# A change to a kernel

A Trainium2 kernel in raw Bass. Each change is traced through the code before it is run; then its result is given, and at the end why.

## The inputs

From the reference program:

~~~python
D_MODEL = 1024
BATCH = 1
SEQ = 256
DEPTH = 2
MEM_LEN = 256
XA_HEADS = 4
XA_HEAD_DIM = D_MODEL // XA_HEADS
D_FF = 256 * ((8 * D_MODEL // 3 + 255) // 256)
BRANCH_W = D_MODEL // 2
S5_GROUP = 16
S5_GROUPS = BRANCH_W // S5_GROUP
S5_STATE = 64
LRU_HEADS = 8
LRU_HEAD_DIM = BRANCH_W // LRU_HEADS
LRU_CONV = 4
LRU_C = 8.0
RW_HEAD_DIM = 64
RW_HEADS = BRANCH_W // RW_HEAD_DIM
RW_DECAY_RANK = 64
RW_A_RANK = 64
RW_GATE_RANK = 128
RW_COLS = 3 * BRANCH_W + RW_DECAY_RANK + RW_A_RANK + RW_GATE_RANK
N_BRANCH = 3
IN_COLS = BRANCH_W + 2 * BRANCH_W + RW_COLS + N_BRANCH * D_MODEL
IN_SPLITS = [BRANCH_W, 2 * BRANCH_W, 3 * BRANCH_W, 3 * BRANCH_W + RW_COLS]
RW_SPLITS = [BRANCH_W, 2 * BRANCH_W, 3 * BRANCH_W, 3 * BRANCH_W + RW_DECAY_RANK,
             3 * BRANCH_W + RW_DECAY_RANK + RW_A_RANK]
ALPHA = (2 * DEPTH) ** 0.25
BETA = (8 * DEPTH) ** -0.25
LN_EPS = 1e-5
RW_GN_EPS = 64e-5
kernel_name = "hybrid_s5_rglru_rwkv7_deepnorm_trunk"
~~~

The reference program's inputs, by name, type and shape:

~~~text
x: float32 [1, 256, 1024]
mem: float32 [1, 256, 1024]
ffn1_wg: float32 [2, 1024, 2816]
ffn1_wu: float32 [2, 1024, 2816]
ffn1_wd: float32 [2, 2816, 1024]
ln1_g: float32 [2, 1024]
ln1_b: float32 [2, 1024]
w_in: float32 [2, 1024, 6400]
s5_lam_re: float32 [2, 32, 64]
s5_lam_im: float32 [2, 32, 64]
s5_log_dt: float32 [2, 32]
s5_b_re: float32 [2, 32, 64, 16]
s5_b_im: float32 [2, 32, 64, 16]
s5_c_re: float32 [2, 32, 16, 64]
s5_c_im: float32 [2, 32, 16, 64]
s5_d: float32 [2, 512]
s5_glu_w1: float32 [2, 512, 1024]
s5_glu_w2: float32 [2, 512, 1024]
lru_conv_w: float32 [2, 4, 512]
lru_conv_b: float32 [2, 512]
lru_wa: float32 [2, 8, 64, 64]
lru_ba: float32 [2, 512]
lru_wx: float32 [2, 8, 64, 64]
lru_bx: float32 [2, 512]
lru_lambda: float32 [2, 512]
lru_w_out: float32 [2, 512, 1024]
rw_mu: float32 [2, 1792]
rw_w0: float32 [2, 512]
rw_w_up: float32 [2, 64, 512]
rw_a0: float32 [2, 512]
rw_a_up: float32 [2, 64, 512]
rw_g_up: float32 [2, 128, 512]
rw_k_k: float32 [2, 512]
rw_k_a: float32 [2, 512]
rw_r_k: float32 [2, 8, 64]
rw_ln_g: float32 [2, 512]
rw_ln_b: float32 [2, 512]
rw_w_out: float32 [2, 512, 1024]
mix_w_out: float32 [2, 1024, 1024]
ln2_g: float32 [2, 1024]
ln2_b: float32 [2, 1024]
xa_wq: float32 [2, 1024, 1024]
xa_wkv: float32 [2, 1024, 2048]
xa_wo: float32 [2, 1024, 1024]
ln3_g: float32 [2, 1024]
ln3_b: float32 [2, 1024]
ffn2_wg: float32 [2, 1024, 2816]
ffn2_wu: float32 [2, 1024, 2816]
ffn2_wd: float32 [2, 2816, 1024]
ln4_g: float32 [2, 1024]
ln4_b: float32 [2, 1024]
~~~

## The kernel

This version passes the check below. Parts that the changes do not touch are left out, as marked.

~~~python
from contextlib import ExitStack
import concourse.bass as bass
import numpy as np
from concourse import mybir
ALU = mybir.AluOpType
ACT = mybir.ActivationFunctionType
AX = mybir.AxisListType
F32 = mybir.dt.float32
F32R = mybir.dt.float32r
P = 128
D = 1024
T = 256
M = 256
L = 2
# ... lines 15 to 18 left out
NW = W // P
NT = T // P
H = T // 2
NS = 16
C = 64
# ... lines 24 to 29 left out
ALPHA = (2 * L) ** 0.25
# ... lines 31 to 36 left out
EDEC = float(np.exp(-0.5))
# ... lines 38 to 51 left out
    at, where = start, {}
# ... lines 53 to 93 left out
def plan():
    zs = [("z", j) for j in (0, 1, 6, 7, 8, 9, 10, 11, 12, 2, 3, 4, 5)]
    mid = [("gate", j) for j in range(4)] + [("w1", 0), ("w2", 0), ("w1", 1), ("w2", 1)]
# ... lines 97 to 103 stand in the diff
            "lru": 2, "rw": 2, "k": 1, "v": 1, "q": 1, "attn": 1}
NOT_WEIGHTS = ("attn", "rowsT", "cT", "bT", "k0", "s5o", "memT")
PLAN = plan()
FFN_KINDS = "gud"
PIECES = [(kind, j, m) for kind, j in PLAN if kind not in NOT_WEIGHTS for m in range(2)]
INDEX = {x: n for n, x in enumerate(PIECES)}
PLAIN = ("w1", "w2", "lru", "rw")
POOL_LO = [("g0", 0, 0), ("g1", 0, 0), ("z", 0, 0)]
# ... lines 112 to 121 left out
ZORD = [x[1] for x in PLAN if x[0] == "z"]
def trunk(nc, io, consts, out):
    with ExitStack() as ctx:
# ... lines 125 to 135 left out
        def sem(name, n=None):
            s = nc.alloc_semaphore(name)
            per_layer[s.name] = n
            return s
        def at(s, n):
            return s, layer[0] * per_layer[s.name] + n
# ... lines 142 to 176 left out
        def pc(name, k=0, n=1):
            a = (PCOL_A if name in PCOL_A else PCOL_B)[name][0]
            return pcol[:, a + k:a + k + n]
        xtok = view(xtok_t, 0, NT, D)
# ... lines 181 to 217 left out
        yT = view(reg_z, 1024, NW, T)
# ... lines 219 to 222 left out
        sw, ra = view(work, 1024, NW, T), view(work, 4096, NW, T)
        dec, rk, eN, eC = (view(reg_r, 1024 * i, NW, T) for i in range(4))
        eP = view(work, 5120, NW, T)
        lora_in = view(work, 9216, 2, T)
        xc = h_ = view(work, 4096, NW, T)
        a_, th_, gi_ = (view(work, 6144 + 1024 * i, NW, T) for i in range(3))
# ... lines 229 to 231 left out
        S0 = [view(reg_a, 5376 + 256 * i, NW, C) for i in range(2)]
        lnbc = view(work, 0, 2, D)
# ... lines 234 to 267 left out
        kkn = small_cols("kkn", 2 * NT * NW)
        nmax, rsum, rinv = (small_cols(n, 2 * XH) for n in ("nmax", "rsum", "rinv"))
        assert used[0] <= 512
        banks = [ctx.enter_context(nc.psum_tensor(f"bank{b}", [P, 512], F32)) for b in range(4)]
        upper = ctx.enter_context(nc.psum_tensor("banks4to7", [P, 2048], F32))
        banks += [upper[:, 512 * b:512 * b + 512] for b in range(4)]
        def bank(b, *dims):
            names = "abcd"[:len(dims)]
            if len(dims) <= 1:
                return banks[b][:, :]
            return banks[b][:, :].rearrange(f"p ({' '.join(names)}) -> p {' '.join(names)}",
                                            **{x: d for x, d in zip(names[1:], dims[1:])})
        def rota(kind, j, b=0):
# ... lines 281 to 292 left out
        s_piece = sem("piece_multiplied", len(PIECES))
# ... lines 294 to 304 left out
        s_lnw = sem("ln_weights_loaded", 128)
# ... lines 306 to 317 left out
        s_lnxa = sem("ln_normalised_act", 8)
# ... lines 319 to 325 stand in the diff
        s_bcT = sem("bc_turned", 6)
# ... lines 327 to 339 left out
        s_lg = sem("lru_gates_product", 2)
# ... lines 341 to 346 stand in the diff
        s_lora_in = sem("rwkv_lora_input", 2)
# ... lines 348 to 351 left out
        s_ss = sem("rwkv_kk_sums", 1)
        s_nrm = sem("rwkv_kk_sums_read", 1)
# ... lines 354 to 356 left out
        s_dec = sem("rwkv_decay_sums", 1)
        s_exp = sem("rwkv_exponentials", 3)
        s_rk = sem("rwkv_rk", 1)
        s_rks = sem("rwkv_rk_scaled", 4)
# ... lines 361 to 386 left out
        s_y = sem("rwkv_y", 4)
        s_ye = sem("rwkv_y_evac", 8)
# ... lines 389 to 471 left out
        def number(kind, j, m, l=None):
# ... lines 473 to 481 left out
        def split_index(kind, j, m=1, ahead=0, l=None, further=True):
# ... lines 483 to 488 left out
        def done_chunk(eng, kind, j):
            eng.wait_ge(*at(s_piece, INDEX[(kind, j, 1)] + 1))
# ... lines 491 to 493 left out
            def mark(self, ins, s):
                ins.then_inc(s, 1)
                self.n[s.name] = self.n.get(s.name, 0) + 1
                return self.n[s.name]
            def then(self, ins, s=None):
                s = s or self.chain
                self.eng.wait_ge(s, self.mark(ins, s))
        block = ctx.enter_context(nc.Block())
        @block.sync
        def _(sp):
            sp.dma_start(cst[:, 0:P], consts[:, 0:P]).then_inc(s_pre, 16)
            for t in range(NT):
                sp.dma_start(xtok[:, t, :], io["x"][0, t * P:(t + 1) * P, :]).then_inc(s_prex[t], 16)
# ... lines 507 to 543 left out
            def piece(l, n):
                kind, j, m = PIECES[n]
                n += l * len(PIECES)
                if n >= RAW:
                    sp.wait_ge(s_piece, n - RAW + 1)
# ... lines 549 to 567 left out
            for t in range(NT):
                sp.wait_ge(s_last[t], 1)
                sp.dma_start(out[0, t * P:(t + 1) * P, :], xtok[:, t, :]).then_inc(s_out, 16)
            sp.wait_ge(s_out, 16 * NT)
        @block.tensor
        def _(pe):
            mm = nc.tensor.matmul
# ... lines 575 to 592 left out
            def half_chunk(kind, j, m, src, ready=None):
# ... lines 594 to 611 left out
                last.then_inc(s_piece, 1)
            def first_chunk(kind, j, n):
# ... lines 614 to 628 left out
                for m in range(2):
# ... lines 630 to 639 left out
                    last.then_inc(s_piece, 1)
# ... lines 641 to 643 left out
            def token_piece(kind, j, m, src, first):
# ... lines 645 to 649 left out
                last.then_inc(s_piece, 1)
# ... lines 651 to 655 left out
            def token_last(kind, j, src):
                ws = [take(kind, j, m) for m in range(2)]
                for t in range(NT):
                    for h in range(2):
                        for m, w in enumerate(ws):
                            last = mm3(banks[4 + 2 * t + h][:, :], [x[:, held(kind, j) + m, t * P:(t + 1) * P] for x in src],
                                       [x[:, 0, 512 * h:512 * (h + 1)] for x in w], False, m == 1)
                            if t == 1 and h == 1:
                                last.then_inc(s_piece, 1)
# ... lines 665 to 690 left out
            def ln_turn(n, between=None):
# ... lines 692 to 698 left out
                last.then_inc(s_lnT, 1)
# ... lines 700 to 702 left out
                for b in (2, 3, 0, 1):
# ... lines 704 to 706 left out
                    turn(1, 2 * b + 1).then_inc(s_lnT, 1)
# ... lines 708 to 732 left out
            for l in range(L):
# ... lines 734 to 738 left out
                def z_chunk():
                    if len(zq) == len(ZORD):
                        first_chunk("z", zq.pop(0), 0)
                    else:
                        by_channel("z", zq.pop(0), xT)
# ... lines 744 to 758 left out
                def s5_out(t):
# ... lines 760 to 770 left out
                    for q in range(4):
                        r = slice(32 * q, 32 * q + 32)
                        mm(o[r, 0, :], k0T[r, t, :], zu2[r, t, :, 0], start=True, stop=False, skip_group_check=True)
# ... lines 774 to 781 left out
                z_chunk()
                s5_k0()
# ... lines 784 to 794 stand in the diff
                while zq:
                    if len(zq) == 1:
                        pe.wait_ge(*at(s_fwd, 8))
                        pe.wait_ge(*at(s_lora_in, 2))
                        for t in range(NW):
                            last = mm(bank(4 + t // 2, 2, T)[:, t % 2, :], ups[0:C, t * P:(t + 1) * P],
                                      lora_in[0:C, 0, :], start=True, stop=True)
                        last.then_inc(s_lora, 1)
                        for t in range(NW):
                            last = mm(bank(6 + t // 2, 2, T)[:, t % 2, :], ups[C:P, t * P:(t + 1) * P],
# ... lines 805 to 816 left out
                last.then_inc(s_ss, 1)
# ... lines 818 to 832 left out
                pe.wait_ge(*at(s_rks, NW))
# ... lines 834 to 863 left out
                for g in range(4):
                    if g == 0:
                        pe.wait_ge(*at(s_lga, 8))
# ... lines 867 to 965 left out
                        solve_V(1)
# ... lines 967 to 974 stand in the diff
                        r = slice(C * par, C * par + C)
                        last = mm(banks[4 + par][r, t * C:(t + 1) * C], G[:, 2 * q + par, 0:C], SV[:, c, h, :],
                                  start=(t == 0), stop=(c == 0), skip_group_check=True)
                    if c >= 1:
                        pe.wait_ge(*at(s_S, c))
                        for h in range(8):
                            t, par = h // 2, h % 2
                            r = slice(C * par, C * par + C)
                            last = mm(banks[4 + par][r, t * C:(t + 1) * C], AR[r, t, c, 0, :], S0[c % 2][r, t, :],
# ... lines 984 to 987 left out
                    for h in range(8):
                        t, par = h // 2, h % 2
                        r = slice(C * par, C * par + C)
                        last = mm(banks[6 + par][0:C, 256 + t * C:256 + (t + 1) * C], X_[r, t * NC + c, :],
# ... lines 992 to 995 left out
                    if c < NC - 1:
                        for h in range(8):
                            t, par = h // 2, h % 2
                            r = slice(C * par, C * par + C)
# ... lines 1000 to 1017 stand in the diff
                for h in range(2):
                    last = mm(banks[4 + h][:, :], const("heads"), yT[:, 2 * h:2 * h + 2, :], start=True, stop=True)
# ... lines 1020 to 1028 left out
                def memory_values(j):
                    o = claim("v", j)
                    for m in range(2):
# ... lines 1032 to 1038 left out
                        last.then_inc(s_piece, 1)
# ... lines 1040 to 1114 left out
        def _(act):
            st = Steps(act, c_act)
            def f(o, i, func, **kw):
                return nc.scalar.activation(o, i, func, **kw)
            hi_at = [0]
            def hi_to(kind, j, m=1, ahead=0, l=None, further=True):
                while hi_at[0] <= split_index(kind, j, m, ahead, l, further):
                    i = hi_at[0]
                    if i >= SPLIT:
                        act.wait_ge(s_piece, SPLITS[i - SPLIT] + 1)
                    loaded(act, SPLITS[i])
                    st.mark(f(hi_flat(i), raw_flat(SPLITS[i]), ACT.Copy), s_hi)
                    hi_at[0] += 1
# ... lines 1128 to 1131 left out
            def ln(n):
                def affine(o, b):
                    for d in (2 * b, 2 * b + 1):
                        ins = f(o[:, d, :], bank(4 + b, 2, T)[:, d % 2, :], ACT.Identity, scale=pc(f"ln{n}_g", d),
                                bias=pc(f"ln{n}_b", d))
                    return ins
                for b in range(2):
                    act.wait_ge(*at(s_lnT, 5 * n + 4 + b))
                    st.mark(affine(xT[0], b), s_xha)
                for b in range(2):
                    st.mark(affine(xf, b), s_xTa)
# ... lines 1143 to 1162 left out
            for b in range(2):
                act.wait_ge(s_preT, 3 + b)
                f(xT[0][:, 2 * b:2 * b + 2, :], bank(4 + b, 2, T), ACT.Copy).then_inc(s_preA, 1)
            for l in range(L):
# ... lines 1167 to 1180 left out
                def prep_evac(kind, bs):
                    for b in bs:
# ... lines 1183 to 1186 left out
                        else:
                            ins = f(view(cT, 512 * b, 512), o, ACT.Copy, scale=-1.0 if b else 1.0)
                            if b == 0:
                                ins = f(cN[0].rearrange("p t c -> p (t c)"), o, ACT.Copy, scale=-1.0)
                        st.mark(ins, s_bce)
                steps = {2: [prep1], 4: [prep2, prep3], 5: [lambda: rotation(0, "u0", 5, 0)],
                         7: [lambda: rotation(1, "u0", 7, 0)], 9: [lambda: prep_evac("cT", (0, 1))]}
                for j in range(NF // 2):
                    if j in steps:
                        hi_to("g0", j)
                    for g in steps.get(j, ()):
                        g()
                    silu(0, j)
# ... lines 1200 to 1207 stand in the diff
                            .then_inc(s_lnw, 16)
                ln_weights(0)
                hi_to("z", ZORD[0], 0, further=False)
                normalise(0, 0)
                prep_evac("bT", (0, 1))
                hi_to("z", ZORD[0], further=False)
                normalise(0, 1)
                ln(0)
# ... lines 1216 to 1236 left out
                for g in range(2):
                    act.wait_ge(*at(s_lora, g + 1))
                    for t in range(NW):
                        st.mark(f((sw, ra)[g][:, t, :], bank(4 + 2 * g + t // 2, 2, T)[:, t % 2, :], ACT.Sigmoid,
                                  bias=pc("a0" if g else "w0", t)), s_lora_a)
                def gate_evac(j):
                    done_chunk(act, "gate", j)
                    if j >= 4:
                        act.wait_ge(*at(s_m, j - 3))
                    st.mark(f(gates[:, 2 * (j % 4):2 * (j % 4) + 2, :], bank(rota("gate", j), 2, T), ACT.Sigmoid),
                            s_gact)
# ... lines 1248 to 1275 stand in the diff
                act.wait_ge(*at(s_tok, 1))
                for b in range(2):
                    st.mark(f(BKtok[:, 4 * b:4 * b + 4, :], bank(4 + b, 4, P), ACT.Copy), s_toke)
                act.wait_ge(*at(s_tok, 2))
# ... lines 1280 to 1286 stand in the diff
                        st.mark(f((a_, gi_)[g][:, t, :], bank(4 + 2 * g + t // 2, 2, T)[:, t % 2, :], ACT.Sigmoid,
                                  bias=pc("bx" if g else "ba", t)), s_lga)
                act.wait_ge(*at(s_lga, 4))
                for t in range(NW):
                    st.mark(f(th_[:, t, :], a_[:, t, :], ACT.Tanh, scale=sp8[:, t:t + 1]), s_lth)
# ... lines 1292 to 1297 stand in the diff
                hi_to("gate", 5, 0)
                gate_evac(4)
                for i in range(5):
# ... lines 1301 to 1304 left out
                    if i == 4:
                        act.wait_ge(*at(s_V, 17))
                        st.mark(f(X_[:, 1::2, :], bank(7, 8, C), ACT.Copy), s_Va)
# ... lines 1308 to 1318 left out
                for c in range(NC):
                    hi_to("gate", 8 + c)
                    act.wait_ge(*at(s_Sa, c + 1))
                    for par in range(2):
                        ins = f(SV[0:C, c, par::2, :], bank(6 + par, 2, NW, C)[0:C, 1], ACT.Copy)
                    st.mark(ins, s_Sae)
                    hi_to("gate", 8 + c, ahead=1)
                    gate_evac(8 + c)
                    if c == 0:
                        done_chunk(act, "lru", 1)
                        act.dma_start(memtok, io["mem"][0].rearrange("(t p) d -> p t d", p=P)).then_inc(s_memld, 16)
# ... lines 1330 to 1336 stand in the diff
                    st.mark(f(memT[0][:, 2 * b:2 * b + 2, :], bank(rota("memT", 0, b), 2, M), ACT.Copy), s_memTe)
                def k_evac(j):
                    done_chunk(act, "k", j)
                    st.mark(f(kmT[:, 2 * j:2 * j + 2, :], bank(rota("k", j), 2, M), ACT.Copy), s_kv)
                def v_evac(j):
                    done_chunk(act, "v", j)
                    st.mark(f(vm[:, :, 256 * j:256 * j + 256], bank(rota("v", j), 2, 256), ACT.Copy), s_kv)
                def merged_hi(j):
                    act.wait_ge(*at(s_m, 8 + j + 1))
                    st.mark(f(merged_r[0][:, 2 * j:2 * j + 2, :], merged[:, 2 * j:2 * j + 2, :], ACT.Copy), s_mh)
# ... lines 1347 to 1365 left out
                merged_hi(3)
# ... lines 1367 to 1380 stand in the diff
                    act.wait_ge(*at(s_mx, h + 1))
                    for t in range(NT):
                        k = NT * h + t
                        ins = f(attn_p[:, h, t, :], banks[rota("attn", h)][:, t * M:(t + 1) * M], ACT.Exp, bias=nmax[:, k:k + 1],
                                scale=1.0 / 16.0, accum_out=rsum[:, k:k + 1])
                    st.mark(ins, s_ex2)
                def q_evac(j):
                    done_chunk(act, "q", j)
                    st.mark(f(qT[:, 2 * j:2 * j + 2, :], bank(rota("q", j), 2, T), ACT.Copy), s_q)
# ... lines 1390 to 1441 left out
        def _(dve):
            st = Steps(dve, c_dve)
            v = nc.vector
            tt, ts, stt = v.tensor_tensor, v.tensor_scalar, v.scalar_tensor_tensor
            lo_at = [0]
            def lo_to(kind, j, m=1, ahead=0, l=None, further=True):
                while lo_at[0] <= split_index(kind, j, m, ahead, l, further):
                    i = lo_at[0]
                    if LO_AT[SPLITS[i]][0] == "dve":
                        dve.wait_ge(s_hi, i + 1)
# ... lines 1452 to 1460 stand in the diff
                            dve.wait_ge(*at(s_acc, 3 * n + 2 * t + h + 1))
                        else:
                            done_chunk(dve, kind, j)
                        x = xtok[:, t, 512 * h:512 * h + 512]
                        ins = stt(x, banks[4 + 2 * t + h][:, :], scale, x, ALU.mult, ALU.add)
                        if h == 1:
                            st.then(ins, s_lny)
                        else:
                            st.then(ins)
# ... lines 1470 to 1475 stand in the diff
                if n == 3 and layer[0] == L - 1:
                    st.then(ts(xtok[:, 1, :], xtok[:, 1, :], mv[1][:, 0:1], rstd[1], ALU.subtract, ALU.mult))
                    return
                x = xtok[:, 1, 512:D]
                st.mark(ts(x, x, mv[1][:, 0:1], rstd[1], ALU.subtract, ALU.mult), s_lnx)
                def affine(o, b):
                    for d in (2 * b, 2 * b + 1):
                        ins = ts(o[:, d, :], bank(4 + b, 2, T)[:, d % 2, :], pc(f"ln{n}_g", d), pc(f"ln{n}_b", d),
                                 ALU.mult, ALU.add)
                    return ins
                for piece in between:
                    lo_to(*piece, further=False)
                for b in range(2, 4):
                    dve.wait_ge(*at(s_lnT, 5 * n + b))
                    st.mark(affine(xT[0], b), s_xhd)
                for piece in after:
                    lo_to(*piece, further=False)
                for b in range(2, 4):
                    sl = slice(2 * b, 2 * b + 2)
                    st.then(affine(xf, b))
                    st.mark(tt(xT[1][:, sl, :], xf[:, sl, :], xT[0][:, sl, :], ALU.subtract), s_xTd)
# ... lines 1497 to 1520 left out
            def prep_a():
                lre, lim, lam = pc("lam_re", 0, NS), pc("lam_im", 0, NS), pc("lam", 0, NW)
# ... lines 1523 to 1547 left out
            def prep_b():
                lre, lim = pc("lam_re", 0, NS), pc("lam_im", 0, NS)
# ... lines 1550 to 1552 left out
                st.then(ts(t2, t1, -2.0, 1.0, ALU.mult, ALU.add))
# ... lines 1554 to 1556 left out
                lo_to("u0", 5)
                st.then(tt(nim, rho, t1, ALU.mult))
                st.then(ts(lbr, nre, 1.0, None, ALU.add))
                st.then(tt(rho2, rho, rho, ALU.mult))
                st.then(tt(t1, lre, lre, ALU.mult))
# ... lines 1562 to 1568 stand in the diff
                st.then(tt(fr, t1, den, ALU.mult))
                st.then(tt(t1, nim, lre, ALU.mult))
                st.then(tt(t2, nre, lim, ALU.mult))
# ... lines 1572 to 1598 left out
            for l in range(L):
                layer[0] = l
                for j in range(NF // 2):
                    lo_to("g0", j, 0)
# ... lines 1603 to 1608 left out
                    if j in (5, 7):
                        rotation_combine((j - 5) // 2, ("g0", j), ("u0", j, 0))
# ... lines 1611 to 1616 stand in the diff
                    sl = slice(4 * t + b, 4 * t + b + 3, 2)
                    cs, sn = (x[:, sl, :].unsqueeze(2).to_broadcast([P, 2, 2, H]) for x in (cosT, sinT))
# ... lines 1619 to 1633 left out
                    lo_to(*piece)
# ... lines 1635 to 1639 left out
                def s5_skip(t):
                    dve.wait_ge(*at(s_y5, t + 1))
# ... lines 1642 to 1649 stand in the diff
                        s5_half(t, b, ("z", ZORD[2 + 2 * t + b]))
                def shift(a, n):
                    before = shifted[:, 0:n, :]
                    st.then(tt(before, zrw[:, a:a + n, 0:T], zrw[:, a:a + n, 1:T + 1], ALU.subtract))
                    for t in range(n):
                        ins = stt(zrw[:, a + t, 1:T + 1], before[:, t, :], pc("mu", a + t), zrw[:, a + t, 1:T + 1],
                                  ALU.mult, ALU.add)
                        st.then(ins, s_shift)
                def convolve(t):
                    st.then(ts(xc[:, t, :], lx[:, t, 0:T], pc("conv_w", t), pc("conv_b", t), ALU.mult, ALU.add))
# ... lines 1660 to 1675 left out
                for t in range(NW):
                    ins = ts(kk[:, t, :], zrw[:, 4 + t, 1:T + 1], pc("k_k", t), None, ALU.mult)
                st.then(ins, s_kk)
                lo_to("z", ZORD[12], 0)
                shift(0, 4)
                lo_to("z", ZORD[12])
                lo_to("gate", 0, 0, further=False)
                shift(8, 4)
                lo_to("gate", 0, further=False)
                s5_skip(NW - 1)
                r_, k_, v_ = (zrw[:, a:a + 4, 1:T + 1] for a in (0, 4, 8))
                dve.wait_ge(*at(s_lora_a, 4))
# ... lines 1688 to 1711 stand in the diff
                dve.wait_ge(*at(s_y5d, NW))
                for t in range(NW):
                    tt(BK[:, t, :, 0, :], ra[:, t, :].rearrange("p (c s) -> p c s", c=NC),
                       eN[:, t, :].rearrange("p (c s) -> p c s", c=NC), ALU.mult)
                    tt(BK[:, t, :, 1, :], k_[:, t, :].rearrange("p (c s) -> p c s", c=NC),
                       eN[:, t, :].rearrange("p (c s) -> p c s", c=NC), ALU.mult)
                dve.wait_ge(*at(s_exp, 2))
                for t in range(NW):
# ... lines 1720 to 1726 stand in the diff
                             eC[:, t, :].rearrange("p (c s) -> p c s", c=NC), ALU.mult)
                st.then(v.tensor_copy(pC, split(eC)[:, :, :, C - 1]), s_ops)
                lo_to("gate", 3, further=False)
# ... lines 1730 to 1736 left out
                def merge(k):
                    j, b = (k % 4) // 2, k % 2
                    sl = slice(2 * (k % 4), 2 * (k % 4) + 2)
                    tmp = (glu if k < 4 else mtmp)[:, 2 * b:2 * b + 2, :]
                    if k < 4:
                        dve.wait_ge(*at(s_gact, k + 1))
                        dve.wait_ge(*at(s_glu, k + 1))
                        done_chunk(dve, "w1", j)
                        st.then(tt(tmp, tmp, bank(rota("w1", j, b), 2, T), ALU.mult))
                        st.then(tt(merged[:, sl, :], tmp, gates[:, sl, :], ALU.mult), s_m)
                        return
                    kind = "lru" if k < 8 else "rw"
                    dve.wait_ge(*at(s_gact, k + 1))
                    done_chunk(dve, kind, j)
                    st.then(tt(tmp, gates[:, sl, :], bank(rota(kind, j, b), 2, T), ALU.mult))
                    st.then(tt(merged[:, sl, :], merged[:, sl, :], tmp, ALU.add), s_m)
# ... lines 1753 to 1760 left out
                merge(0)
                merge(1)
                G4 = G.rearrange("p (q h) s -> p q h s", h=2)
                def masked_G(g):
                    dve.wait_ge(*at(s_G, g + 1))
# ... lines 1766 to 1775 stand in the diff
                masked_G(3)
                def lru(t):
                    st.then(v.tensor_tensor_scan(h_[:, t, :], a_[:, t, :], gi_[:, t, :], 0.0, ALU.mult, ALU.add))
# ... lines 1779 to 1784 left out
                dve.wait_ge(*at(s_N, 1))
# ... lines 1786 to 1797 stand in the diff
                dve.wait_ge(*at(s_Nb, 6))
# ... lines 1799 to 1805 stand in the diff
                for i in range(5):
# ... lines 1807 to 1810 left out
                    if i < 3:
                        lo_to("gate", 5 + i, further=False)
# ... lines 1813 to 1815 left out
                    if i == 4:
                        dve.wait_ge(*at(s_V, 18))
                        st.mark(v.tensor_copy(X_[:, 0::2, :], bank(6, 8, C)), s_Vd)
                        for k in range(4, 8):
                            merge(k)
                        break
                    dve.wait_ge(*at(s_W, 2 * i + 2))
# ... lines 1823 to 1832 stand in the diff
                    dve.wait_ge(*at(s_U, c + 1))
# ... lines 1834 to 1836 left out
                    lo_to("gate", 8 + c, further=False)
                    if c < NC - 1:
                        dve.wait_ge(*at(s_Sn, c + 1))
                        pcb = pC[:, :, c:c + 1].to_broadcast([P, NW, C])
                        src, new = bank(7, 2, NW, C)[:, 0], S0[(c + 1) % 2]
                        if c:
                            st.then(tt(new, src, S0[c % 2], ALU.add))
# ... lines 1844 to 1876 left out
                merge(8)
                merge(9)
# ... lines 1879 to 1881 left out
                merge(10)
                merge(11)
                lo_to("mix", 0, 0)
                merged_lo(2)
# ... lines 1886 to 1892 stand in the diff
                    k = slice(NT * h, NT * h + NT)
                    st.then(v.tensor_reduce(nmax[:, k], bank(rota("attn", h), NT, M), AX.X, ALU.max))
                    st.then(ts(nmax[:, k], nmax[:, k], -1.0 / 16.0, None, ALU.mult), s_mx)
                def normalise(h):
# ... lines 1897 to 1899 left out
                    for t in range(NT):
                        ins = ts(attn_p[:, h, t, :], attn_p[:, h, t, :], rinv[:, NT * h + t:NT * h + t + 1], None,
# ... lines 1902 to 1934 left out
            dve.wait_ge(*at(s_lnw, 32 * 4))
            st.then(tt(xtok[:, 1, :], xtok[:, 1, :], lnbc[:, 0, :], ALU.mult))
            tt(xtok[:, 1, :], xtok[:, 1, :], lnbc[:, 1, :], ALU.add).then_inc(s_last[1], 1)
        @block.gpsimd
        def _(pool):
# ... lines 1940 to 1944 left out
            def ln(n, first=None):
                final = n == 3 and layer[0] == L - 1
                if first:
                    piece_lo(*first)
                for t in range(NT):
                    pool.wait_ge(*at(s_lnv, NT * n + t + 1))
                    st.then(tt(rstd[t], vare[t], NEG_HALF, ALU.pow), s_lnr)
                    st.mark(g.tensor_scalar(nbias[t], mv[t][:, 0:1], rstd[t], -1.0, ALU.mult, ALU.mult), s_lnb)
                pool.wait_ge(*at(s_lnw, 32 * (n + 1)))
                if final:
                    pool.wait_ge(*at(s_lnxa, NT * n + 1))
                    st.then(tt(xtok[:, 0, :], xtok[:, 0, :], lnbc[:, 0, :], ALU.mult))
                    tt(xtok[:, 0, :], xtok[:, 0, :], lnbc[:, 1, :], ALU.add).then_inc(s_last[0], 1)
                    return
                for b in range(2):
                    pool.wait_ge(*at(s_xTa, 2 * n + b + 1))
                    sl = slice(2 * b, 2 * b + 2)
# ... lines 1962 to 1968 stand in the diff
                n = number(kind, j, m, l)
# ... lines 1970 to 1977 left out
            piece_lo("g0", 0, 0, 0)
            for l in range(L):
# ... lines 1980 to 1983 left out
                g.tensor_copy(prow[r0:r0 + NS, 0, :].rearrange("s (g q) -> s g q", g=2),
                              dt_raw[r0:r0 + NS, :].unsqueeze(2).to_broadcast([NS, 2, 64])).then_inc(s_dtx, 1)
# ... lines 1986 to 2026 left out
                pool.wait_ge(*at(s_nrm, 1))
# ... lines 2028 to 2057 left out
~~~

## The check

Each version is built for the chip and then run in the instruction-level simulator with its race detector on. The run must end, and the outputs must be finite and agree with the reference within bounds. A version can fail by a data race, a semaphore race, a deadlock, NaN or inf, wrong values, a read of memory that it has not written, or a refusal by the build. The simulator fills memory that was never written with NaN and refuses most reads of bytes that still belong to an earlier tile.

## Change 1, to the kernel above

~~~diff
--- before.py
+++ after.py
@@ -97,7 +97,7 @@
     mid += [("gate", j) for j in range(4, 8)] + [("lru", 0), ("lru", 1)] + [("gate", j) for j in range(8, 12)]
     mid += [("memT", 0)] + [("k", j) for j in range(4)] + [("v", 0), ("rw", 0), ("rw", 1), ("v", 1)]
     mid += [("mix", j) for j in range(4)] + [("v", 2), ("v", 3)]
-    zs = [zs[0], ("k0", 0)] + zs[1:5] + [("s5o", 0)] + zs[5:7] + [("s5o", 1)] + zs[7:9] + [("s5o", 2)] + zs[9:] + [("s5o", 3)]
+    zs = [zs[0], ("k0", 0)] + zs[1:6] + [("s5o", 0)] + zs[6:8] + [("s5o", 1)] + zs[8:10] + [("s5o", 2)] + zs[10:] + [("s5o", 3)]
     out = ffn_items(0) + [("bT", 0)] + zs + mid + [("q", j) for j in range(4)] + [("attn", h) for h in range(XH)]
     return out + [("wo", j) for j in range(4)] + ffn_items(1)
 BANKS_OF = {"rowsT": 1, "memT": 4, "cT": 2, "bT": 4, "k0": 1, "s5o": 1, "g0": 1, "u0": 1, "g1": 1, "u1": 1, "z": 1, "gate": 1, "w1": 2, "w2": 2,
@@ -319,7 +319,8 @@
         s_lnT = sem("ln_turned", 20)
         s_xTa = sem("xT_from_act", 8)
         s_xTd = sem("xT_from_dve", 8)
-        s_xg = sem("x_tok_gain_applied", 16)
+        s_xg = sem("x_tok_gain_applied", 14)
+        s_xgd = sem("x_tok_scaled_by_dve", 2)
         s_p1 = sem("prep_dve", 4)
         s_p2 = sem("prep_act", 6)
         s_p3 = sem("prep_pool", 6)
@@ -341,6 +342,7 @@
         s_lga = sem("lru_gates_act", 12)
         s_lth = sem("lru_tanh", 4)
         s_lq = sem("lru_square", 1)
+        s_gx = sem("lru_input_gated", 1)
         s_lm = sem("lru_multiplier", 1)
         s_yl = sem("lru_y", 4)
         s_shift = sem("rwkv_shifted", 14)
@@ -784,11 +786,12 @@
                 z_chunk()
                 s5_in(0)
                 for step in (("in", 1), None, ("out", 0), ("in", 2), None, ("out", 1), ("in", 3), None, ("out", 2), None):
-                    if step is None or step[0] == "in" and step[1] == 1:
+                    if step is None or step == ("in", 1):
+                        z_chunk()
                         z_chunk()
                     if step is None:
-                        z_chunk()
-                    elif step[0] == "in":
+                        continue
+                    if step[0] == "in":
                         s5_in(step[1])
                     else:
                         s5_out(step[1])
@@ -967,8 +970,6 @@
                 pe.wait_ge(*at(s_Va, 9))
                 pe.wait_ge(*at(s_Vd, 9))
                 for c in range(NC):
-                    if c >= 1:
-                        pe.wait_ge(*at(s_ye, 2 * c))
                     for h in range(8):
                         t, par = h // 2, h % 2
                         q = t * NC + c
@@ -1000,18 +1001,20 @@
                             last = mm(banks[7][r, t * C:(t + 1) * C], BKtok[:, t * NC + c, C * par:C * par + C],
                                       SV[:, c, h, :], start=True, stop=True)
                         last.then_inc(s_Sn, 1)
+                    if c >= 1:
+                        pe.wait_ge(*at(s_ye, 2 * c))
                     for h in range(8):
                         t, par = h // 2, h % 2
                         q = t * NC + c
                         r = slice(C * par, C * par + C)
-                        o = banks[4 + par][r, 256 + t * C:256 + (t + 1) * C]
+                        o = banks[5 - par][r, 256 + t * C:256 + (t + 1) * C]
                         last = mm(o, SV[:, c, h, :], G[:, 2 * q + par, C:P], start=(t == 0), stop=(c == 0),
                                   skip_group_check=True)
                     if c >= 1:
                         for h in range(8):
                             t, par = h // 2, h % 2
                             r = slice(C * par, C * par + C)
-                            last = mm(banks[4 + par][r, 256 + t * C:256 + (t + 1) * C], S0[c % 2][r, t, :],
+                            last = mm(banks[5 - par][r, 256 + t * C:256 + (t + 1) * C], S0[c % 2][r, t, :],
                                       AR[r, t, c, 1, :], start=False, stop=True, skip_group_check=True)
                     last.then_inc(s_y, 1)
                 pe.wait_ge(*at(s_ye, 2 * NC))
@@ -1200,8 +1203,9 @@
                     hidden_hi(0, j)
                 def ln_weights(n):
                     if n or layer[0]:
-                        act.wait_ge(*at(s_xg, 2 * NT * n))
+                        act.wait_ge(*at(s_xg, max(4 * n - 2, 0)))
                     if n == 1:
+                        act.wait_ge(*at(s_xgd, 2))
                         act.wait_ge(*at(s_yrw, 1))
                     for k, x in enumerate("gb"):
                         act.dma_start(lnbc[:, k, :], io[f"ln{n + 1}_{x}"][l].unsqueeze(0).to_broadcast([P, D]))\
@@ -1248,28 +1252,26 @@
                 hi_to("gate", 1, 0)
                 gate_evac(0)
                 hi_to("gate", 2, 0)
-                gate_evac(1)
+                act.wait_ge(*at(s_rk, 1))
+                for t in range(NW):
+                    st.mark(f(rk[:, t, :], rk[:, t, :], ACT.Copy, scale=pc("r_k", t)), s_rks)
+                act.wait_ge(*at(s_dec, 1))
+                st.mark(f(eN, dec, ACT.Exp, scale=EDEC), s_exp)
+                st.mark(f(eP, sw, ACT.Exp, scale=-EDEC), s_exp)
+                st.mark(f(eC, dec, ACT.Exp, scale=-EDEC), s_exp)
                 act.wait_ge(*at(s_lora, 3))
                 for h in range(2):
                     st.mark(f(gRW[:, 2 * h:2 * h + 2, :], bank(6 + h, 2, T), ACT.Copy), s_lora_a)
                 hi_to("gate", 2)
-                act.wait_ge(*at(s_dec, 1))
-                st.mark(f(eN, dec, ACT.Exp, scale=EDEC), s_exp)
-                st.mark(f(eP, sw, ACT.Exp, scale=-EDEC), s_exp)
-                st.mark(f(eC, dec, ACT.Exp, scale=-EDEC), s_exp)
                 hi_to("gate", 3, 0)
-                act.wait_ge(*at(s_rk, 1))
-                for t in range(NW):
-                    st.mark(f(rk[:, t, :], rk[:, t, :], ACT.Copy, scale=pc("r_k", t)), s_rks)
-                hi_to("gate", 3)
                 for t in range(NW):
                     act.wait_ge(*at(s_y5d, t + 1))
                     st.mark(f(zu[:, t, :], zu[:, t, :], ACT.Gelu_apprx_tanh), s_ys5)
-                gate_evac(2)
-                gate_evac(3)
+                for j in range(1, 4):
+                    gate_evac(j)
                 def glu_sigmoid(j):
-                    done_chunk(act, "w2", j)
                     for b in range(2):
+                        act.wait_ge(*at(s_piece, INDEX[("w2", j, b)] + 1))
                         if j:
                             act.wait_ge(*at(s_m, b + 1))
                         st.mark(f(glu[:, 2 * b:2 * b + 2, :], bank(rota("w2", j, b), 2, T), ACT.Sigmoid), s_glu)
@@ -1280,7 +1282,7 @@
                 for b in range(2):
                     st.mark(f(SV[C:P, :, 2 * b:2 * b + 2, :], bank(4 + b, 4, 2, C)[C:P], ACT.Copy), s_toke)
                 glu_sigmoid(0)
-                hi_to("gate", 4, 0)
+                hi_to("gate", 4, 0, further=False)
                 for g in range(2):
                     act.wait_ge(*at(s_lg, g + 1))
                     for t in range(NW):
@@ -1292,6 +1294,7 @@
                 act.wait_ge(*at(s_lth, 4))
                 for t in range(NW):
                     st.mark(f(a_[:, t, :], a_[:, t, :], ACT.Exp, scale=sp8n[:, t:t + 1]), s_lga)
+                hi_to("gate", 4)
                 act.wait_ge(*at(s_lq, 1))
                 st.mark(f(th_, th_, ACT.Sqrt), s_lm)
                 glu_sigmoid(1)
@@ -1330,7 +1333,7 @@
                     act.wait_ge(*at(s_y, c + 1))
                     for par in range(2):
                         r = slice(C * par, C * par + C)
-                        st.mark(f(yT[r, :, C * c:C * c + C], bank(4 + par, 2, NW, C)[r, 1], ACT.Copy), s_ye)
+                        st.mark(f(yT[r, :, C * c:C * c + C], bank(5 - par, 2, NW, C)[r, 1], ACT.Copy), s_ye)
                 hi_to("k", 0)
                 for b in range(4):
                     act.wait_ge(*at(s_memT, b + 1))
@@ -1367,14 +1370,14 @@
                 hi_to("mix", 0)
                 v_evac(1)
                 hi_to("v", 2, 0, further=False)
+                hi_to("v", 2, 1, further=False)
+                hi_to("v", 3, 0, further=False)
                 normalise(1, 0)
-                hi_to("v", 2, 1, further=False)
+                hi_to("v", 3, 1, further=False)
                 normalise(1, 1)
-                hi_to("v", 3, 0, further=False)
                 v_evac(2)
-                hi_to("v", 3, 1, further=False)
+                hi_to("q", 0, 0, further=False)
                 ln(1)
-                hi_to("q", 0, 0)
                 v_evac(3)
                 hi_to("q", 0)
                 def softmax_exp(h):
@@ -1452,9 +1455,9 @@
                         n = SPLITS[i]
                         st.mark(tt(lo_flat(n), raw_flat(n), hi_flat(i), ALU.subtract), s_lo["dve"])
                     lo_at[0] += 1
-            def ln(n, kind, j, scale, after, within=(), between=()):
+            def ln(n, kind, j, scale, after, within=(), between=(), halfway=()):
                 if n or layer[0]:
-                    dve.wait_ge(*at(s_xg, 2 * NT * n))
+                    dve.wait_ge(*at(s_xg, max(4 * n - 2, 0)))
                 for t in range(NT):
                     for h in range(2):
                         if t == 0 or h == 0:
@@ -1470,6 +1473,9 @@
                         st.then(v.bn_stats(stats[t][:, 6 * h:6 * h + 6], x))
                     st.then(v.bn_aggr(mv[t], stats[t]))
                     st.mark(ts(vare[t], mv[t][:, 1:2], LNE, None, ALU.add), s_lnv)
+                    if t == 0:
+                        for piece in halfway:
+                            lo_to(*piece, further=False)
                 for piece in within:
                     lo_to(*piece, further=False)
                 dve.wait_ge(*at(s_lnr, NT * n + NT))
@@ -1562,7 +1568,8 @@
                 st.then(tt(t2, lim, lim, ALU.mult))
                 st.then(tt(den, t1, t2, ALU.add))
                 st.then(v.reciprocal(den, den))
-                lo_to("u0", 5, 1, 1)
+            def prep_c():
+                lre, lim = pc("lam_re", 0, NS), pc("lam_im", 0, NS)
                 st.then(tt(t1, nre, lre, ALU.mult))
                 st.then(tt(t2, nim, lim, ALU.mult))
                 st.then(tt(t1, t1, t2, ALU.add))
@@ -1611,6 +1618,9 @@
                     if j == 5:
                         prep_b()
                     hidden(0, j)
+                    if j == 5:
+                        lo_to("g0", 6, 0)
+                        prep_c()
                 lo_to("d0", NF // 2 - 1, further=False)
                 ln(0, "d0", NF // 2 - 1, 0.5 / ALPHA, [("z", ZORD[0])])
                 def s5_half(t, b, piece):
@@ -1642,8 +1652,13 @@
                     u = zu2[:, t].rearrange("p k j -> p j k")
                     y = banks[rota("s5o", t)][:, 0:T].rearrange("p (j k) -> p j k", j=2)
                     st.then(stt(u, u, pc("s5_d", t), y, ALU.mult, ALU.add), s_y5d)
+                lo_to("z", ZORD[1], further=False)
+                dve.wait_ge(*at(s_lnw, 32))
+                dve.wait_ge(*at(s_lnT, 5))
+                st.then(tt(xtok[:, 1, :], xtok[:, 1, :], lnbc[:, 0, :], ALU.mult), s_xgd)
+                st.then(tt(xtok[:, 1, :], xtok[:, 1, :], lnbc[:, 1, :], ALU.add), s_xgd)
                 lo_to("z", ZORD[1])
-                dve.wait_ge(*at(s_xg, 2 * NT))
+                dve.wait_ge(*at(s_xg, 2))
                 for t in range(NW):
                     for b in range(2):
                         lo_to("z", ZORD[2 + 2 * t + b], 0)
@@ -1688,24 +1703,25 @@
                 for t in range(NW):
                     ins = v.tensor_tensor_scan(dec[:, t, :], const("reset"), sw[:, t, :], 0.0, ALU.mult, ALU.add)
                 st.then(ins)
+                lo_to("gate", 1, 0, further=False)
                 st.then(tt(sw, dec, sw, ALU.subtract), s_dec)
-                lo_to("gate", 1, 0, further=False)
                 dve.wait_ge(*at(s_lora_a, 8))
                 for t in range(NW):
                     ins = ts(rk[:, t, :], ra[:, t, :], pc("k_a", t), omka[:, t:t + 1], ALU.mult, ALU.add)
                 st.then(ins)
+                dve.wait_ge(*at(s_ss, 1))
+                st.mark(ts(kkn, banks[4][:, 0:2 * NT * NW], 1e-12, None, ALU.add), s_nrm)
                 st.then(tt(k_, k_, rk, ALU.mult))
                 st.then(tt(rk, r_, k_, ALU.mult), s_rk)
                 lo_to("gate", 1, further=False)
-                dve.wait_ge(*at(s_ss, 1))
-                st.mark(ts(kkn, banks[4][:, 0:2 * NT * NW], 1e-12, None, ALU.add), s_nrm)
                 lo_to("gate", 2, 0, further=False)
+                lo_to("gate", 2, further=False)
                 dve.wait_ge(*at(s_kkb, 1))
                 for h in range(2):
                     ins = tt(kk[:, 2 * h:2 * h + 2, :], kk[:, 2 * h:2 * h + 2, :], bank(4 + h, 2, T), ALU.mult)
                 st.then(ins, s_kkn)
                 st.then(stt(ra, kk, -1.0, ra, ALU.mult, ALU.mult))
-                lo_to("gate", 2, further=False)
+                lo_to("gate", 3, 0, further=False)
                 def split(x):
                     return x.rearrange("p t (c s) -> p t c s", c=NC)
                 dve.wait_ge(*at(s_exp, 1))
@@ -1720,7 +1736,6 @@
                     ins = tt(AR[:, t, :, 0, :], kk[:, t, :].rearrange("p (c s) -> p c s", c=NC),
                              eP[:, t, :].rearrange("p (c s) -> p c s", c=NC), ALU.mult)
                 st.then(ins)
-                lo_to("gate", 3, 0, further=False)
                 dve.wait_ge(*at(s_exp, 3))
                 for t in range(NW):
                     ins = tt(AR[:, t, :, 1, :], r_[:, t, :].rearrange("p (c s) -> p c s", c=NC),
@@ -1766,10 +1781,12 @@
                     for par in range(2):
                         st.mark(tt(G4[:, 4 * g:4 * g + 4, par, :], bank(4 + 2 * (g % 2) + par, 4, P),
                                    const("maskG").unsqueeze(1).to_broadcast([P, 4, P]), ALU.mult), s_Ge)
+                dve.wait_ge(*at(s_lga, 8))
+                st.mark(tt(gi_, gi_, xc, ALU.mult), s_gx)
                 masked_G(0)
                 masked_G(1)
                 dve.wait_ge(*at(s_lga, 12))
-                st.then(tt(gi_, gi_, xc, ALU.mult))
+                dve.wait_ge(*at(s_gx, 1))
                 st.then(tt(h_, a_, a_, ALU.mult))
                 st.then(stt(th_, h_, 1.0, th_, ALU.add, ALU.mult), s_lq)
                 masked_G(2)
@@ -1786,12 +1803,13 @@
                 for par in range(2):
                     st.mark(tt(V_[:, par], bank(4 + par, 8, C),
                                const("off1T").unsqueeze(1).to_broadcast([P, NQ // 2, C]), ALU.mult), s_Nb)
+                merge(2)
                 for par in range(2):
                     dve.wait_ge(*at(s_N, 2 + par))
                     st.mark(tt(M_[C * par:C * par + C], *masked("strictT", par), ALU.mult), s_Nb)
                 lo_to("gate", 4, 0, further=False)
-                merge(2)
                 lo_to("gate", 4, further=False)
+                merge(3)
                 for par in range(2):
                     dve.wait_ge(*at(s_N, 4 + par))
                     st.mark(tt(W_[C * par:C * par + C], *masked("off1", par), ALU.mult), s_Nb)
@@ -1799,7 +1817,6 @@
                 st.then(tt(W_, W_, eye, ALU.add), s_Wi)
                 V16 = V_.rearrange("p a k c -> p (a k) c")
                 st.then(tt(V16, V16, eye, ALU.add), s_Vi)
-                merge(3)
                 lo_to("gate", 5, 0, further=False)
                 dve.wait_ge(*at(s_lm, 1))
                 st.then(tt(gi_, gi_, th_, ALU.mult))
@@ -1823,10 +1840,10 @@
                     st.mark(v.tensor_copy(W_[:, 0::2, :], bank(6, 8, C)), s_Wd)
                     dve.wait_ge(*at(s_V, 4 * i + 2))
                     st.mark(v.tensor_copy(V_[C:P, 0], bank(5, 8, C)[C:P]), s_Vd)
+                    if i < 2:
+                        lo_to("gate", 6 + i, 0, further=False)
                     dve.wait_ge(*at(s_V, 4 * i + 4))
                     st.mark(v.tensor_copy(V_[C:P, 1], bank(7, 8, C)[C:P]), s_Vd)
-                    if i < 2:
-                        lo_to("gate", 6 + i, 0, further=False)
                     if i == 3:
                         lo_to("gate", 8, further=False)
                 for c in range(NC):
@@ -1886,7 +1903,7 @@
                 lo_to("mix", 0)
                 merged_lo(3)
                 lo_to("v", 2, 0, further=False)
-                ln(1, "mix", 3, 1.0 / ALPHA, [("v", 3)], [("v", 2)], [("v", 3, 0)])
+                ln(1, "mix", 3, 1.0 / ALPHA, [("q", 0, 0)], [("v", 3, 0)], [("v", 3)], [("v", 2)])
                 lo_to("q", 0)
                 def score_max(h):
                     dve.wait_ge(*at(s_sc, h + 1))
@@ -1962,7 +1979,7 @@
                     st.mark(tt(xT[1][:, sl, :], xf[:, sl, :], xT[0][:, sl, :], ALU.subtract), s_xTp)
                 pool.wait_ge(*at(s_xTd, 2 * n + 2))
                 pool.wait_ge(*at(s_lnT, 5 * n + 5))
-                for t in range(NT):
+                for t in range(NT if n else 1):
                     st.then(tt(xtok[:, t, :], xtok[:, t, :], lnbc[:, 0, :], ALU.mult), s_xg)
                     st.then(tt(xtok[:, t, :], xtok[:, t, :], lnbc[:, 1, :], ALU.add), s_xg)
             def piece_lo(kind, j, m, l=None):
~~~

### Trace

1. Hunks, in order.
- Plan: `s5o` items 0, 1 and 2 move one z later.
- `s_xg` 16→14 per layer; new `s_xgd` (2) and `s_gx` (1).
- PE: z chunks regrouped around `s5_in`/`s5_out`. The `s_ye` wait moves down, and y goes to `banks[5 - par]`.
- ACT: `ln_weights` waits; rk scaling and exps before `s_lora` 3; `gate_evac` 1..3 grouped; `hi_to("gate", 3)` removed; `glu_sigmoid` waits per half; y read from `5 - par`; v/q splits moved.
- DVE: `halfway`; `prep_c`; token 1 gain and bias of ln 0; `s_nrm` earlier; `gi_` product earlier; merges and splits moved.
- Pool: one token for n = 0.

2. Plan against PE. The plan places 6 z before `s5o` 0, then 8, 10 and 13. On PE, two initial calls, two at `("in", 1)` and two at the first None give 6 before out 0. The next None gives 8 before out 1, the next 10 before out 2, and the last 12. `while zq` does the thirteenth with `len(zq) == 1`, so the lora block still runs. Orders agree and the total number of claims is unchanged.

3. Can the z order block DVE? ZORD[2] and [3] are split within t = 0, which needs input 0. PE then issues input 1 before ZORD[4] and [5]; input 2 precedes [6],[7], and input 3 precedes [8],[9]. No half requires an input that PE issues after the chunk being split. With four rotating banks, as the deferral suggests, the bank of `s5o` 0 returns at z 8, formerly z 7: a looser demand on `s5_skip(0)`. Input 3 is issued before z 8. No cycle appears.

4. Count of `s_xg`. Pool gives 2 for n = 0, then 4 each for n = 1, 2, 3: 14. Waits `max(4 * n - 2, 0)` are 0, 2, 6, 10, exactly the totals before each ln. In layer 1, n = 0 waits 14, all of layer 0. The last ln of the last layer returns early, with no later wait. DVE waits `at(s_xg, 2)`, reachable.

5. Who orders the new `xtok[:, 1, :]` writes? Before them DVE waits `s_lnw` 32 (both DMAs) and `s_lnT` 5, after every turn that reads xtok. ACT's normalisation of its half precedes the turns. Pool touches only `t = 0`. Both writes chain by `st.then` on `s_xgd`, ending at 2. The next overwrite of `lnbc` waits for `s_xg` 2 and `s_xgd` 2. That also prevents later DMA increments from satisfying the earlier `s_lnw` wait.

6. `lnbc` covers work 0..2047 and `sw` starts at 1024. Could a later writer catch DVE still reading? DVE completes both reads before any `s5_half`. ACT writes `sw` after `s_lora`, which PE raises after `s_fwd` 8. Left-out Pool and ACT lines decide nothing more here; the printed path is ordered.

7. y banks. U with par 0 writes bank 4, partitions 0-63, columns 0-255; par 1 writes bank 5, partitions 64-127. y with par 0 now writes bank 5, partitions 0-63, columns 256-511; par 1 writes bank 4, partitions 64-127. At c = 1, U writes while ACT may still read y of c = 0, since the wait moved. In bank 4 U uses quadrants 0,1 and ACT quadrants 2,3; bank 5 is the mirror. The Trainium skill's PSUM page says different quadrants of one bank may be accessed at once, and that `first_mm` clears only the quadrants written. So neither collision nor lost bits.

8. y(c) itself waits `s_ye` 2c: 2, 4, 6 for c = 1, 2, 3, matching two marks per trip. ACT reads `bank(5 - par, ...)[r, 1]`, the same place. Both passes of y use `5 - par`; t = 0 starts, so later t find cleared bits. At c = 0, bank 4's upper half is newly written, after `s_Va` 9 and `s_Vd` 9. The final `banks[4 + h]` product waits 2 * NC.

9. S0 lost a wait too? DVE overwrites `S0[(c + 1) % 2]` after `s_Sn` c+1, which PE issues behind y(c-1). The skill states that matmuls complete in program order, so that reader is finished. SV has its own c index.

10. ACT reorder. It waits `s_rk`, whose DVE path needs `s_lora_a` 8 (already given), `s_ss` and the split of gate 1; none needs the moved exps. `eP` fills work 5120..6143 before `s_lora` 3. Could PE still read s5 data there? `s_rk` now follows DVE's `s_ss` wait, and PE raises `s_ss` after the z/s5 work. `s_dec` protects the exp inputs.

11. Does `gate_evac(3)` ever get its second half? `hi_to("gate", 3)` is gone; `hi_to("gate", 3, 0)` remains with `further` at its default True. The body of `split_index` is left out. The argument name, and the now explicit `further=False` on gate 4 followed by a new `hi_to("gate", 4)`, fit a default reaching one split beyond, giving (3, 1). If it did not, PE and ACT would block. This remains an uncertainty, not a fault shown.

12. Deferring `gate_evac(1)`: gates 0..3 occupy four banks and gate 0 is evacuated early. The Gelus need only `s_y5d`, which precedes this DVE section. The w1 product needs those Gelus anyway.

13. `glu_sigmoid` reads bank b after piece (w2, j, b). The body of `half_chunk` is left out; two banks per w2 chunk and two halves fit one bank per half.

14. `gi_` product: DVE waits `s_lga` 8, which PE also needs before G. `xc` aliases `h_`, yet `h_` is written after `s_gx` 1. ACT's tanh and exp touch `th_` and `a_` only.

15. `prep_c` redefines `lre` and `lim`; `t1`, `t2`, `den` persist. It runs after `hidden(0, 5)`. Signals from `prep_b` could not have been needed by ACT's j = 4 step, since that would already have blocked. The ln 1 splits follow ACT's new order: v 2 and (v,3,0) before normalise 0, (v,3,1) before normalise 1, (q,0,0) before the affine.

16. Weighing: no printed line gives a certain fault. The riskiest new access is U beside ACT's y read, closed by opposite quadrants through `banks[5 - par]` and by `s_ye` 2c before y. Residual risk is a deadlock through the split look-ahead, or an early w2 bank read. The forecast is a pass.

Verdict before the run: it passes the check (chance of passing: 80 in 100).

### Result

The version passed the check. It also gave the right result on a Trainium2 chip.

## Why change 1 passed

A near version failed with a data race:

~~~text
PsumBankConflict: PSUM bank conflict (core 0): Activation READ(banks4to7) and the earlier PE WRITE(banks4to7) both use PSUM bank 4, partitions 0-31, and nothing orders them: the earlier instruction is PE instruction #3463 and engine Activation is only synchronized with PE instructions through #3456.
Prior Instruction I-4873 :  PE Matmult out=[dt.float32@banks4to7_set+192:[[2048, 64], [1, 64]]] in=[dt.float32@region_r_56_set+7040:[[8192, 128], [1, 64]], dt.float32@region_r_56_set+3328:[[8192, 128], [1, 64]]] start_tensor_calc=False stop_tensor_calc=False tile_size=(128, 64) tile_position=(0, 0) 
[cut]
~~~

From that version to this one:

~~~diff
--- before.py
+++ after.py
@@ -1008,5 +1008,5 @@
                         q = t * NC + c
                         r = slice(C * par, C * par + C)
-                        o = banks[4 + par][r, 256 + t * C:256 + (t + 1) * C]
+                        o = banks[5 - par][r, 256 + t * C:256 + (t + 1) * C]
                         last = mm(o, SV[:, c, h, :], G[:, 2 * q + par, C:P], start=(t == 0), stop=(c == 0),
                                   skip_group_check=True)
@@ -1015,5 +1015,5 @@
                             t, par = h // 2, h % 2
                             r = slice(C * par, C * par + C)
-                            last = mm(banks[4 + par][r, 256 + t * C:256 + (t + 1) * C], S0[c % 2][r, t, :],
+                            last = mm(banks[5 - par][r, 256 + t * C:256 + (t + 1) * C], S0[c % 2][r, t, :],
                                       AR[r, t, c, 1, :], start=False, stop=True, skip_group_check=True)
                     last.then_inc(s_y, 1)
@@ -1334,5 +1334,5 @@
                     for par in range(2):
                         r = slice(C * par, C * par + C)
-                        st.mark(f(yT[r, :, C * c:C * c + C], bank(4 + par, 2, NW, C)[r, 1], ACT.Copy), s_ye)
+                        st.mark(f(yT[r, :, C * c:C * c + C], bank(5 - par, 2, NW, C)[r, 1], ACT.Copy), s_ye)
                 hi_to("k", 0)
                 for b in range(4):
~~~

Letting U of chunk c issue before `pe.wait_ge(*at(s_ye, 2 * c))` lets PE write a PSUM bank that ACT may still be reading for y of chunk c-1. The line that keeps this legal is `o = banks[5 - par][r, 256 + t * C:256 + (t + 1) * C]`, with the same `5 - par` in the accumulating product and in ACT's copy. U with par 0 writes bank 4, partitions 0-63. y with par 0 now uses bank 5, partitions 0-63. ACT's reads in bank 4 are then on partitions 64-127, and bank 5 is the mirror.

The near version kept `4 + par`. Its message names an ACT read and a PE write on bank 4, partitions 0-31. The write is at `banks4to7` +192, 64 columns wide, with K = 128 and with start and stop both False. That fits the first pass of U at c >= 1 with t = 3, par 0, whose columns are 192-255. Its number, #3463, is seven past #3456. That fits U's seventh matmul directly behind the last y product that ACT waited for.

The deciding rule, that different column ranges do not help but different quadrants do, is in the PSUM page of the Trainium skill. The message applies it by bank and partitions. Before the change, the `s_ye` wait ahead of U protected the `4 + par` layout.

The trace in hindsight. The forecast was right. Step 7 decided it: it put U and ACT's y read in opposite quadrants of each bank, and the near version's message names exactly the pair that this separates. Step 8 closed y itself with `s_ye` 2, 4, 6.



Step 3 rested on a guess about the bank rotation, step 11 on the left-out `split_index`, steps 12 and 13 on left-out bank rotation and `half_chunk`. Step 15 did not test whether ACT's rotation at j = 5 needs `prep_c`. The pass settles the doubts about a deadlock through the split look-ahead and about an early w2 bank read.

To carry over. When a wait that kept PE out of a bank under evacuation is moved later, compare bank and 32-partition quadrant of each newly overlapping write and read; disjoint columns of one bank give no protection, while different quadrants do.
